# A change to a kernel

A Trainium2 kernel in raw Bass. Each change is traced through the code before it is run; then its result is given, and at the end why.

## The inputs

From the reference program:

~~~python
D_MODEL = 2048
BATCH = 1
SEQ = 256
DEPTH = 2
CHUNK = 64
QBLOCK = 128
N_A_LAYERS = DEPTH // 2
N_B_LAYERS = DEPTH - N_A_LAYERS
EXPAND = 2
W_A = EXPAND * D_MODEL
POOL_WINDOWS = (2, 4, 8, 16)
N_POOL_GROUPS = len(POOL_WINDOWS)
G_A = W_A // N_POOL_GROUPS
N_HEADS = 16
QK_NOPE = 128
QK_ROPE = 64
QK_HEAD = QK_NOPE + QK_ROPE
V_HEAD = 128
KV_LORA = 512
Q_LORA = 512
W_B = N_HEADS * V_HEAD
ROPE_THETA = 10000.0
EPS = 1e-6
DEPTH_2 = 1
HEAD_DIM = 64
A_HEADS = 16
A_KV_HEADS = 2
WINDOW = 128
BLOCK = 128
B_HEADS = 16
KV_RANK = 256
IDX_HEADS = 16
IDX_DIM = 64
TOPK_MAX = 256
NUM_BUCKETS = 32
MAX_DISTANCE = 128
D_FF = 5632
CONV_WIDTH = 3
NEG_INF = -1e30
IDX_SCALE = IDX_DIM ** -0.5 * IDX_HEADS ** -0.5
MIX_WIDTH = (A_HEADS + B_HEADS) * HEAD_DIM
A_Q = A_HEADS * HEAD_DIM
A_KV = A_KV_HEADS * HEAD_DIM
B_Q = B_HEADS * HEAD_DIM
I_Q = IDX_HEADS * IDX_DIM
IN_WIDTH = A_Q + 2 * A_KV + B_Q + KV_RANK + I_Q + IDX_DIM + IDX_HEADS
_drawn_inputs = setup_inputs
def setup_inputs(seed=0):
    out = dict(first_inputs(seed))
    for name, value in second_inputs(seed + 1).items():
        if name != "x":
            out[name + "_2"] = value
    return out
def setup_inputs(seed=0):
    import zlib
    import numpy as np
    out = dict(_drawn_inputs(seed))
    spreads = {}
    factors = {'a_norm_g': 3.294,
     'a_scale': 4.562,
     'kv_norm_g': 8.0,
     'kv_latent_g': 8.0,
     'k_norm_g': 8.0,
     'b_norm_g': 8.0,
     'b_q_latent_g': 8.0,
     'b_q_norm_g': 8.0,
     'norm_attn_2': 17.196,
     'attn_sinks_2': 64.0,
     'kv_norm_2': 64.0,
     'norm_ffn_2': 33.792,
     'conv_b_2': 62.104,
     'norm_final_2': 7.812,
     'b_mod_2': 3.54,
     'rel_bias_2': 8.0}
    for name, (base, spread) in spreads.items():
        noise = np.random.default_rng([zlib.crc32(name.encode()), seed]).standard_normal(out[name].shape)
        drawn = base * np.exp(spread * noise) if base else spread * noise
        out[name] = __import__('jax').numpy.asarray(drawn.astype(out[name].dtype))
    for name, factor in factors.items():
        out[name] = (out[name] * factor).astype(out[name].dtype)
    return out
~~~

## The kernel

This version passes the check below. Parts that the changes do not touch are left out, as marked.

~~~python
from contextlib import ExitStack
import numpy as np
import concourse.bass as bass
from concourse import mybir
F32 = mybir.dt.float32
F32R = mybir.dt.float32r
I32 = mybir.dt.int32
ALU = mybir.AluOpType
ACT = mybir.ActivationFunctionType
AX = mybir.AxisListType
P = 128
TOK = 256
HALVES = TOK // P
D = 2048
KD = D // P
EPS = 1e-6
NEG = -1e30
POOL_WINDOWS = (2, 4, 8, 16)
GROUPS = len(POOL_WINDOWS)
# ... lines 20 to 22 left out
HEADS = 16
NOPE, ROPE, VD, LORA = 128, 64, 128, 512
QK = NOPE + ROPE
CHUNK = 64
PAIRS = HEADS // 2
HD = 64
TILES = HEADS * HD // P
RANK = 256
# ... lines 31 to 36 stand in the diff
IDX_SCALE = HD ** -0.5 * HEADS ** -0.5
COL_QA, COL_KA, COL_VA, COL_QB, COL_C, COL_QI, COL_KW = 0, 1024, 1152, 1280, 2304, 2560, 3584
# ... lines 39 to 42 left out
RING = 4
AHEAD = 3
SLAB_K = 2
SLAB_N = 512
SLAB = SLAB_K * SLAB_N
SC = P + TOK
V_A_NORM, V_A_SCALE, V_KV_NORM, V_KV_LAT, V_B_NORM, V_Q_LAT = 0, 16, 48, 64, 68, 84
# ... lines 50 to 52 left out
TWO_PI_A = 6.28125
TWO_PI_B = float(np.float32(np.round((2 * np.pi - TWO_PI_A) * 2 ** 21) / 2 ** 21))
TWO_PI_C = float(2 * np.pi - TWO_PI_A - TWO_PI_B)
ROUND = 1.5 * 2 ** 23
PI_CLAMP = 3.1415925
def constants():
    q = np.arange(P)[:, None]
    parts = {}
    parts["ident"] = np.eye(P)
    parts["dup0"] = (np.arange(P)[:, None] == np.arange(P)[None] % HD)
    parts["dup1"] = (np.arange(P)[:, None] == HD + np.arange(P)[None] % HD)
    k0, k1 = np.arange(P)[None], np.arange(TOK)[None]
# ... lines 65 to 71 stand in the diff
    parts["rwindow"] = np.tile(np.array([1 / w for w in POOL_WINDOWS])[None], (P, 1))
    parts["inv_freq"] = np.tile(np.float32(10000.0) ** (-np.arange(0, ROPE, 2, dtype=np.float32) / np.float32(ROPE)), 4)[:, None]
# ... lines 74 to 76 left out
    exact = BUCKETS // 2
    large = exact + (np.log(np.maximum(n, 1).astype(np.float32) / exact) / np.log(128 / exact) * (BUCKETS - exact)).astype(np.int32)
# ... lines 79 to 85 stand in the diff
        at += a.shape[1]
    return np.ascontiguousarray(np.concatenate([a.astype(np.float32) for a in parts.values()], 1)), cols
SB_END = 229344
LOW, MOD_AT, W_AT, MID, H_AT, FAR = 16512, 73824, 82048, 114816, 148288, 181056
# ... lines 90 to 100 stand in the diff
        due = max(due, x + min(y - x, (n - a) * (y - x) // (b - a))) if n >= a else due
    return due
def ff_at(i):
    return FF_AT + (16 + 24 * (i - 1) if i else 0)
class Count:
    def __init__(self):
        self.k = 0
    def step(self, n=1):
        self.k += n
    def value(self, add=0):
        return self.k + add
    def total(self):
        return self.k
    def slot(self, ring):
        return self.k % ring
    def turn(self, ring, add=0):
        return self.k // ring + add
def two_block_kernel(nc, t, out, cols):
    fixed = ExitStack()
    with fixed:
# ... lines 121 to 128 left out
        def sem(name):
            return fixed.enter_context(nc.semaphore(name))
        low = home(LOW, MOD_AT)
# ... lines 132 to 138 stand in the diff
        rms_std = low("rms_std", [P, TOK])
        rms_inv = low("rms_inv", [P, TOK])
        mod = low("mod", [P, 6, KD])
# ... lines 142 to 148 stand in the diff
        sinks = low("sinks", [P, HEADS])
        x_sq = low("x_sq", [P, HALVES, 4])
# ... lines 151 to 153 left out
        mod_acc = home(MOD_AT, W_AT)("mod_acc", [P, D])
# ... lines 155 to 158 left out
        h_hi = h_sb("h_hi", [P, KD, TOK], F32R)
        h_lo = h_sb("h_lo", [P, KD, TOK], F32R)
        mod_sb = home(MOD_RAW_AT, SB_END)
        mod_raw = [mod_sb(f"mod_raw{s}", [P, 1024]) for s in range(MOD_RING)]
        def tab(name, a=0, b=None, rows=P):
            lo, hi = cols[name]
            return table[0:rows, lo + a:(hi if b is None else lo + b)]
        acc = [fixed.enter_context(nc.psum_tensor(f"acc{s}", [P, 4, TOK], F32)) for s in range(2)]
        sums = fixed.enter_context(nc.psum_tensor("sums", [P, 2, 512], F32))
        side = fixed.enter_context(nc.psum_tensor("side", [P, 2, 512], F32))
        rms_sum, lat_sum = sums[:, 0, 0:TOK], sums[:, 1, 0:TOK]
        acc_banks = [a[:, :, :].rearrange("p (b j) t -> p b (j t)", b=2) for a in acc]
        bias_lines = nc.dram_tensor("bias_lines", [2 * HEADS, P, SC], F32)
        pos = home(MOD_RAW_AT - 1024, MOD_RAW_AT)("pos", [P, TOK], I32)
        mid = home(MID, H_AT)
        x_tok = mid("x_tok", [P, HALVES, D])
        rows = [mid(f"vec_rows{s}", [P, P]) for s in range(4)]
        mid, far = home(MID, H_AT), home(FAR, MOD_RAW_AT - 1024)
        pool_hi = far("pool_hi", [P, 8, TOK], F32R)
        pool_lo = far("pool_lo", [P, 8, TOK], F32R)
        y_hi = far("y_hi", [P, 8, TOK], F32R)
        y_lo = far("y_lo", [P, 8, TOK], F32R)
# ... lines 181 to 186 stand in the diff
        gate_b = mid("gate_b", [P, HEADS, TOK])
        kq = [mid(f"kq{s}", [P, 4, TOK]) for s in range(2)]
# ... lines 189 to 193 left out
        mid = far = home(FAR, FAR + 16384)
# ... lines 195 to 206 left out
        kr_rot = far("kr_rot", [P, TOK])
# ... lines 208 to 214 stand in the diff
        q_hi = far("q_hi", [P, 4, TOK], F32R)
        q_lo = far("q_lo", [P, 4, TOK], F32R)
        m_kinv = far("m_kinv", [P, 2 * TOK])
        mid = home(MID, H_AT)
# ... lines 219 to 223 left out
        bias = far("bias", [P, HEADS, TOK])
# ... lines 225 to 243 left out
        mid, far = home(MID, H_AT), home(FAR, SB_END)
# ... lines 245 to 256 left out
        ident_in, table_in, vec_in, rel_in, pos_in, bias_in, bias_out, sinks_in = map(sem, (
            "ident_in", "table_in", "vec_in", "rel_in", "pos_in", "bias_in", "bias_out", "sinks_in"))
        rope_rows_in = sem("rope_rows_in")
        x_in = [sem(f"x_in{m}") for m in range(4)]
        const_set, x_turned, vec_turned, vec_ready, line_sum, line_ready = map(sem, (
            "const_set", "x_turned", "vec_turned", "vec_ready", "line_sum", "line_ready"))
# ... lines 263 to 268 left out
        y_hi_ready, y_lo_ready = map(sem, ("y_hi_ready", "y_lo_ready"))
        csilu_ready, mod_summed, mod_ready = map(sem, ("csilu_ready", "mod_summed", "mod_ready"))
        mod_landed = [sem(f"mod_landed{s}") for s in range(MOD_RING)]
        lat_sq, lat_stat, lat_std, lat_norm, lat_hi_ready, lat_lo_ready = map(sem, (
            "lat_sq", "lat_stat", "lat_std", "lat_norm", "lat_hi_ready", "lat_lo_ready"))
        angle_ready, trig_ready, kr_ready, kr_done = map(sem, ("angle_ready", "trig_ready", "kr_ready", "kr_done"))
        m_ksq, m_sq, m_swapped, m_folded, gate_ready, m_stat, m_std, m_recip, m_diag_ready, m_spread, m_kinv_ready, m_qk, m_score, m_max_ready, m_exp, m_prob_ready, \
# ... lines 276 to 282 stand in the diff
            att.append({n: sem(f"{kind}_{n}") for n in (
                "score", "max", "exp", "inv", "prob", "turned", "turned_in", "pv", "mix_hi", "mix_lo")})
        conv_silu_ready, f_hi_ready, f_lo_ready = map(sem, ("conv_silu_ready", "f_hi_ready", "f_lo_ready"))
        fin_ready, fin_turned, fin_inv = map(sem, ("fin_ready", "fin_turned", "fin_inv"))
        y_copied = sem("y_copied")
        y_scaled = [sem(f"y_scaled{m}") for m in range(4)]
        y_stored = sem("y_stored")
        dve_step = sem("dve_step")
        mod_used = sem("mod_used")
# ... lines 292 to 298 left out
        def f32(ap):
            return ap.bitcast(F32)
# ... lines 301 to 303 left out
        def _(sp):
            slabs = Count()
            def load(src, k, n):
                sp.wait_ge(lo_ready, slabs.value(1))
                s = slabs.slot(RING)
# ... lines 309 to 314 stand in the diff
            ident_cols = slice(*cols["ident"])
            assert ident_cols.start == 0
            sp.dma_start(table[:, ident_cols], t["consts"][:, ident_cols]).then_inc(ident_in, 16)
# ... lines 318 to 323 left out
            def pool_out(g):
                for m in range(4):
                    stream(a_out, G_A, g * G_A, m * SLAB_N)
            def late_vectors():
# ... lines 328 to 332 left out
                sp.dma_start(rows[3][0:3 * KF - P, :], taps[P:3 * KF, :]).then_inc(vec_in, 16)
                sp.dma_start(rows[3][3 * KF - P:4 * KF - P, :], t["conv_b_2"][0].rearrange("(r c) -> r c", c=P)).then_inc(vec_in, 16)
            for g in range(GROUPS):
                for half in range(2):
                    for r in range(0, D, SLAB_K * P):
                        load(a_in[bass.ds(r, SLAB_K * P), bass.ds(g * G_A + half * SLAB_N, SLAB_N)], SLAB_K, SLAB_N)
# ... lines 339 to 351 stand in the diff
            stream(t["b_w_in"][0], D, 0, 0)
# ... lines 353 to 372 left out
            for w in (t["w_uk_2"], t["w_uv_2"]):
                for r in range(RANK // P):
                    sp.wait_ge(lo_ready, slabs.value(1))
                    s = slabs.slot(RING)
# ... lines 377 to 382 stand in the diff
                        stream(t["w_out_2"][0], D // 2, r * (D // 2), i * 1024 + m * SLAB_N)
# ... lines 384 to 402 left out
        def _(gp):
            for row, swapped, g in ((V_KR, V_KRS, t["k_norm_g"]), (V_QR, V_QRS, t["b_q_norm_g"][0])):
                for rep in range(2):
                    gp.dma_start(rows[0][row:row + 1, rep * ROPE:(rep + 1) * ROPE], g[NOPE:QK].unsqueeze(0)).then_inc(rope_rows_in, 16)
                    for half in range(2):
                        lo = rep * ROPE + half * (ROPE // 2)
# ... lines 409 to 415 stand in the diff
            w_mod = t["w_mod_2"][0]
            loads = Count()
            for v in range(6):
                for j in range(MOD_TILES):
# ... lines 420 to 425 left out
                    if loads.total() == MOD_HELD + MOD_RING:
                        for m in range(1, 4):
                            gp.wait_ge(sq_ready, m + 1)
# ... lines 429 to 438 stand in the diff
                    pr, inv = prob[p % AHEAD], a_inv[p % AHEAD]
                    for half, (lo, hi) in enumerate(((0, P), (P, SC))):
# ... lines 441 to 449 stand in the diff
            slabs, done, macros, groups, lats = (Count() for _ in range(5))
            def split(n):
                for _ in range(n):
                    s = slabs.slot(RING)
                    act.wait_ge(raw_landed[s], slabs.turn(RING, 1) * 16)
                    act.wait_ge(slab_used, slabs.value(1))
                    act.activation(w_hi[s][:, :], raw[s][:, :], ACT.Copy).then_inc(hi_ready, 1)
                    slabs.step()
# ... lines 458 to 497 left out
            def h_part(j, shift=None, hi=h_hi):
                norms.step()
                act.wait_ge(norm_ready, norms.value())
                x = tmp[j // 2 % 2][:, j % 2 * 2:j % 2 * 2 + 2, :]
                if shift is None:
                    last = act.activation(hi[:, 2 * j:2 * j + 2, :], x, ACT.Copy)
                else:
                    for n in range(2):
                        c = 2 * j + n
                        last = act.activation(hi[:, c, :], x[:, n, :], ACT.Identity, bias=mod[:, shift, c:c + 1])
                last.then_inc(h_hi_ready, 1)
            def h_split(shift=None):
                for j in range(KD // 2):
                    h_part(j, shift)
# ... lines 512 to 522 left out
            act.activation(x_ms[:, :], x_ms[:, :], ACT.Sqrt, bias=eps[:, :], scale=1.0 / D).then_inc(std_ready, 1)
            split(RING - 1)
            act.wait_ge(vec_ready, 1)
            act.activation(silu_c[:, :], vec[:, V_C:V_C + KD], ACT.Silu).then_inc(csilu_ready, 1)
            h_split()
            pools = Count()
            def split_to(n):
                split(n - slabs.total())
            def pooled_hi(q):
                pools.step()
                act.wait_ge(pool_ready, pools.value())
                act.activation(pool_hi[:, 4 * q:4 * q + 4, :], tmp[q][:, :, :], ACT.Copy).then_inc(pool_hi_ready, 1)
# ... lines 535 to 566 stand in the diff
                for j in (2 * m, 2 * m + 1):
                    h_part(j, hi=hk_hi)
# ... lines 569 to 608 left out
            for m in range(4):
                split(8 if m < 3 else 6)
                if m == 3:
                    split_queries(2)
# ... lines 613 to 628 stand in the diff
                macros.step()
                act.wait_ge(m_pv, pairs.value(1))
                act.activation(vs[slot][:, :, :], acc[s][:, 2:4, :], ACT.Copy)
                act.activation(tmp[0][:, 0:2, :], acc[s][:, 0:2, :], ACT.Square).then_inc(m_ksq, 1)
# ... lines 633 to 701 left out
            m_hi(PAIRS - 1)
# ... lines 703 to 721 stand in the diff
            for i in range(3):
                for m in range(2):
# ... lines 724 to 734 stand in the diff
            s = product(8)
            taken(act.activation(proj[:, 24:28, :], acc[s][:, :, :], ACT.Copy))
# ... lines 737 to 739 left out
            def attention(kind):
                sm = att[kind]
                for step in range(TILES + 3):
# ... lines 743 to 752 left out
                    if step < TILES:
                        pr, a = prob[step % AHEAD], step % AHEAD
                        act.wait_ge(sm["max"], step + 1)
                        for half, (lo, hi) in enumerate(((0, P), (P, SC))):
                            for e in range(2):
                                last = act.activation(pr[:, e, lo:hi], pr[:, e, lo:hi], ACT.Exp,
                                                      bias=a_neg[a][:, half, e:e + 1], accum_out=a_sum[a][:, half, e:e + 1])
                        if kind == 0:
# ... lines 761 to 768 stand in the diff
                    act.wait_ge(idx_added, p - AHEAD + 1)
                act.activation(prob[p % AHEAD][:, :, :], acc_banks[p % 2][:, :, 0:SC], ACT.Relu).then_inc(idx_relu, 1)
            for o in ([kb[:, 4 * n:4 * n + 4, :] for n in range(2)], [vb_tok[:, n, :] for n in range(2)]):
                done.step(2)
                act.wait_ge(slab_used, done.value(RING))
# ... lines 774 to 825 left out
        def _(dve):
# ... lines 827 to 832 left out
            def link(ins):
                steps.step()
                ins.then_inc(dve_step, 1)
                dve.wait_ge(dve_step, steps.value())
# ... lines 837 to 851 left out
            def split(n):
                for _ in range(n):
                    s = slabs.slot(RING)
                    dve.wait_ge(hi_ready, slabs.value(1))
                    dve.tensor_tensor(w_lo[s][:, :], raw[s][:, :], f32(w_hi[s][:, :]), ALU.subtract).then_inc(lo_ready, 1)
                    slabs.step()
                    mod_tiles()
# ... lines 859 to 874 left out
            def col(c, n=1, rows=P):
                return vec[0:rows, c:c + n]
# ... lines 877 to 894 left out
            def norm_parts(first, gain, shift=None, inv=rms_inv[:, :], hi=h_hi, lo=h_lo):
                def part(j):
                    return tmp[j // 2 % 2][:, j % 2 * 2:j % 2 * 2 + 2, :]
                def scaled(j):
                    if first + j >= 4:
                        dve.wait_ge(h_lo_ready, first + j - 3)
                    for n in range(2):
                        c = 2 * j + n
                        if inv is not None:
                            last = dve.scalar_tensor_tensor(part(j)[:, n, :], xT[:, c, :], gain(c), inv, ALU.mult, ALU.mult)
                        else:
                            last = dve.tensor_scalar(part(j)[:, n, :], xT[:, c, :], gain(c), None, ALU.mult)
                    last.then_inc(norm_ready, 1)
                def low(j):
                    dve.wait_ge(h_hi_ready, first + j + 1)
                    c = 2 * j
                    if shift is None:
                        last = dve.tensor_tensor(lo[:, c:c + 2, :], part(j), f32(hi[:, c:c + 2, :]), ALU.subtract)
                    else:
                        for n in range(2):
                            last = dve.scalar_tensor_tensor(lo[:, c + n, :], part(j)[:, n, :], mod[:, shift, c + n:c + n + 1],
                                                            f32(hi[:, c + n, :]), ALU.add, ALU.subtract)
                    last.then_inc(h_lo_ready, 1)
                return scaled, low
            def norm(first, gain, shift=None, inv=rms_inv[:, :]):
                scaled, low = norm_parts(first, gain, shift, inv)
                scaled(0)
                scaled(1)
                for j in range(KD // 2):
                    low(j)
                    if j + 2 < KD // 2:
                        scaled(j + 2)
            sq_adds, squares = Count(), Count()
            def add_squares(m):
# ... lines 929 to 932 left out
                dve.tensor_tensor(tmp[0][:, :, :], tmp[0][:, :, :], tmp[1][:, :, :], ALU.add).then_inc(sq_added, 1)
            dve.wait_ge(vec_turned, 1)
            dve.tensor_copy(vec[:, :], side[:, 0, 0:V_ROWS]).then_inc(vec_ready, 1)
# ... lines 936 to 943 stand in the diff
                if scale is None:
                    taken(dve.tensor_tensor(xT[:, bass.ds(m, 4), :], acc[s][:, :, :], xT[:, bass.ds(m, 4), :], ALU.add))
                else:
                    for n in range(4):
                        x = flat(xT[:, bass.ds(m + n, 1), :])
                        last = dve.scalar_tensor_tensor(x, acc[s][:, n, :], mod[:, scale, bass.ds(m + n, 1)], x, ALU.mult, ALU.add)
                    taken(last)
            mods = Count()
            def take_mod(v):
                mods.step()
                dve.wait_ge(mod_summed, mods.value())
                m = flat(mod[:, bass.ds(v, 1), :])
                dve.tensor_tensor(m, side[:, 1, 0:KD], vec[:, bass.ds(v * KD + V_BMOD, KD)], ALU.add).then_inc(mod_ready, 1)
# ... lines 957 to 959 left out
            def split_to(n):
                split(n - slabs.total())
# ... lines 962 to 976 left out
            def pooled_lo(q):
# ... lines 978 to 980 left out
                dve.tensor_tensor(pool_lo[:, c, :], tmp[q][:, :, :], f32(pool_hi[:, c, :]), ALU.subtract).then_inc(pool_lo_ready, 1)
            def gate(g, q):
                s = product(4)
                for n in range(4):
# ... lines 985 to 997 stand in the diff
                    dve.wait_ge(acc_taken[macros.slot(2)], macros.turn(2, 2))
# ... lines 999 to 1009 stand in the diff
                pool(g, 0)
                split_to(at + 16)
                pooled_lo(0)
                split_to(at + 20)
# ... lines 1014 to 1026 stand in the diff
            scaled, low = norm_parts(8, lambda c: col(V_KV_NORM + c), inv=None, hi=hk_hi, lo=hk_lo)
# ... lines 1028 to 1035 stand in the diff
                scaled(2 * m + 1)
                split(1)
# ... lines 1038 to 1069 left out
            latent(kq[0], 4, V_KV_LAT, c_hi, c_lo)
            split(6)
# ... lines 1072 to 1093 stand in the diff
                dve.wait_ge(kr_ready, 1)
                dve.scalar_tensor_tensor(kr_rot[:, :], kr_raw[:, :], col(V_KR), cos[:, :], ALU.mult, ALU.mult)
                link(dve.scalar_tensor_tensor(kr_swap[:, :], kr_swap[:, :], col(V_KRS), sin[:, :], ALU.mult, ALU.mult))
                dve.tensor_tensor(kr_rot[:, :], kr_rot[:, :], kr_swap[:, :], ALU.add).then_inc(kr_done, 1)
            dve.wait_ge(line_sum, 1)
            dve.tensor_copy(lines[:, :], side[0:2 * HEADS, 1, 0:SC]).then_inc(line_ready, 1)
            for m in range(4):
# ... lines 1101 to 1108 stand in the diff
                if m >= 2:
# ... lines 1110 to 1207 left out
            dve.wait_ge(mod_ready, 6)
            dve.scalar_tensor_tensor(gain2[:, :], mod[:, 4, :], 1.0, col(V_NORM_FFN, KD), ALU.add, ALU.mult)
            for i in range(3):
                split(16)
# ... lines 1212 to 1220 stand in the diff
            split(2)
            done.step(8 + 2)
            macros.step(2)
            dve.wait_ge(side_done, 2)
# ... lines 1225 to 1228 left out
            def attention(kind):
# ... lines 1230 to 1246 left out
                def reciprocals(p):
# ... lines 1248 to 1251 left out
                    dve.reciprocal(a_inv[a][:, :, :], a_sum[a][:, :, :]).then_inc(sm["inv"], 1)
                def mix_low(p):
# ... lines 1254 to 1260 stand in the diff
                    if 0 <= step - 1 < TILES:
# ... lines 1262 to 1265 left out
            dve.tensor_copy(idx[:, 0:P], tab("causal_mask", P, TOK))
            link(dve.tensor_copy(idx[:, P:SC], tab("causal_mask")))
# ... lines 1268 to 1377 left out
        def _(pe):
# ... lines 1379 to 1382 left out
            def mm(o, lhsT, rhs, start=False, stop=False):
                return pe.matmul(o, lhsT, rhs, start=start, stop=stop, skip_group_check=True)
            def w_slot(k, n):
                s = slabs.slot(RING)
                hi = w_hi[s][:, 0:k * n].rearrange("p (k n) -> p k n", k=k)
                lo = w_lo[s][:, 0:k * n].rearrange("p (k n) -> p k n", k=k)
                pe.wait_ge(lo_ready, slabs.value(RING + 1))
                return hi, lo
            def set_free():
                s = macros.slot(2)
# ... lines 1393 to 1399 stand in the diff
                    if before:
                        before(s)
                    for i, (c0, rows) in enumerate(tiles):
                        o = a[0:rows, i, :]
                        for kk in range(k):
                            x = s * k + kk + x0
                            first = s == 0 and kk == 0 and i % 2 == 0
                            end = s == n_slabs - 1 and kk == k - 1 and (i % 2 == 1 or i == len(tiles) - 1)
# ... lines 1408 to 1413 stand in the diff
            def sum_squares(k_tiles, o, x, first, end):
# ... lines 1415 to 1449 left out
            def mod_sum():
                mods.step()
                pe.wait_ge(mod_used, mods.value() * MOD_TILES)
                if mods.total() > 1:
                    pe.wait_ge(mod_ready, mods.value())
# ... lines 1455 to 1460 stand in the diff
                    pe.wait_ge(pool_lo_ready, pools.value(s // 2 + 1))
# ... lines 1462 to 1484 stand in the diff
            def latent_sum(x, k):
                lats.step()
                pe.wait_ge(lat_sq, lats.value())
                sum_squares(k, lat_sum, x, True, True).then_inc(lat_stat, 1)
            def query_latent(s):
                h_ready(16)(s)
# ... lines 1491 to 1506 stand in the diff
            def m_keys(between=None):
                a = acc[set_free()]
                for s in range(2):
                    hi, lo = w_slot(2, 512)
# ... lines 1511 to 1616 left out
            mod_sum()
# ... lines 1618 to 1625 stand in the diff
            for n in range(2):
# ... lines 1627 to 1771 left out
    consts, cols = constants()
# ... lines 1773 to 1780 left out
~~~

## The check

Each version is built for the chip and then run in the instruction-level simulator with its race detector on. The run must end, and the outputs must be finite and agree with the reference within bounds. A version can fail by a data race, a semaphore race, a deadlock, NaN or inf, wrong values, a read of memory that it has not written, or a refusal by the build. The simulator fills memory that was never written with NaN and refuses most reads of bytes that still belong to an earlier tile.

## Change 1, to the kernel above

~~~diff
--- before.py
+++ after.py
@@ -31,6 +31,7 @@
 TOPK = 64
 WINDOW = 128
 BUCKETS = 32
+WINDOW_ROW, CAUSAL_ROW = 32, 64
 DFF = 5632
 KF = DFF // P
 FBLOCKS = DFF // 512
@@ -65,7 +66,6 @@
     parts["chunk_mask"] = np.concatenate([np.where(k0 // CHUNK <= q // CHUNK, 0, NEG),
                                           np.where(k1 // CHUNK <= (q + P) // CHUNK, 0, NEG)], 1)
     dist = q + P - k1
-    parts["window_mask"] = np.where((dist >= 0) & (dist < WINDOW), 0, NEG)
     parts["causal_mask"] = np.where(dist >= 0, 0, NEG)
     t = np.arange(PAD)
     parts["rcount"] = np.tile(np.concatenate([1 / np.minimum(t + 1, w) for w in POOL_WINDOWS])[None], (P, 1))
@@ -79,7 +79,13 @@
     bucket = np.where(n < exact, n, np.minimum(large, BUCKETS - 1))
     onehot = np.zeros((P, SC))
     onehot[bucket[n >= 0], np.arange(SC)[n >= 0]] = 1
+    onehot[WINDOW_ROW] = np.where((n >= 0) & (n < WINDOW), 0, NEG)
+    onehot[CAUSAL_ROW] = np.where(n >= 0, 0, NEG)
     parts["onehot"] = onehot
+    mask_rows = np.zeros((P, 2 * HEADS))
+    mask_rows[WINDOW_ROW, :HEADS] = 1
+    mask_rows[CAUSAL_ROW, HEADS:] = 1
+    parts["mask_rows"] = mask_rows
     cols, at = {}, 0
     for name, a in parts.items():
         cols[name] = (at, at + a.shape[1])
@@ -90,11 +96,13 @@
 MOD_RING = 3
 MOD_RAW_AT = SB_END - MOD_RING * 4096
 GROUP_AT = [0] + [40 + 56 * g for g in range(GROUPS)]
+GATE_AT = [16, 72, 128, 168]
+GATED_AT = [40, 96, 152, 192]
 MOD_TILES = 2 * KD
 KV_AT, PAIRS_AT, OUT_AT, IN2_AT, MIX_AT, FF_AT = 224, 273, 305, 337, 399, 431
-MOD_PACE = ((4, 0), (64, 32), (70, 32), (124, 64), (130, 64), (184, 96), (190, 96), (206, 106), (241, 106), (269, 128),
+MOD_PACE = ((16, 0), (62, 32), (74, 32), (122, 64), (134, 64), (188, 96), (202, 96), (214, 104), (241, 104), (268, 128),
             (279, 128), (333, 160), (343, 160), (383, 192))
-MOD_HELD = 106
+MOD_HELD = 104
 def mod_due(n):
     due = 0
     for (a, x), (b, y) in zip(MOD_PACE, MOD_PACE[1:]):
@@ -132,7 +140,7 @@
         xT = low("xT", [P, KD, TOK])
         raw = [low(f"raw{s}", [P, SLAB]) for s in range(RING)]
         tmp = [low(f"tmp{s}", [P, 4, TOK]) for s in range(2)]
-        table = low("table", [P, t["consts"].shape[1]])
+        table = low("table", [P, cols["mask_rows"][0]])
         vec = low("vec", [P, V_ROWS])
         ones = low("ones", [P, TOK])
         eps = low("eps", [P, 1])
@@ -142,7 +150,7 @@
         gain1 = low("gain1", [P, KD])
         gain2 = low("gain2", [P, KD])
         silu_c = low("silu_c", [P, KD])
-        rel = low("rel", [BUCKETS, 2 * HEADS])
+        rel = low("rel", [3 * BUCKETS, 2 * HEADS])
         lines = low("lines", [2 * HEADS, SC])
         cos = low("cos", [P, TOK])
         sin = low("sin", [P, TOK])
@@ -181,6 +189,7 @@
         gate_a = mid("gate_a", [P, 8, TOK])
         csum = mid("csum", [P, 4, PAD + TOK])
         first16 = mid("first16", [P, 4, PAD])
+        y_two = [(y_hi, y_lo), (mid("y_mid_hi", [P, 8, TOK], F32R), mid("y_mid_lo", [P, 8, TOK], F32R))]
         hk_hi = home(FAR, FAR + 16384)("hk_hi", [P, KD, TOK], F32R)
         hk_lo = home(MID, MID + 16384)("hk_lo", [P, KD, TOK], F32R)
         mid = home(MID, H_AT)
@@ -208,7 +217,7 @@
         kr_sq = far("kr_sq", [ROPE, TOK])
         qr = [far(f"qr{s}", [P, TOK]) for s in range(2)]
         vs = [far(f"vs{s}", [P, HALVES, 2 * VD]) for s in range(2)]
-        angle = [v[:, n, :] for v in vs for n in range(2)]
+        angle = [a[:, :] for a in (sin, cos, rms_std, rms_inv)]
         far = home(FAR + 16384, MOD_RAW_AT - 1024)
         c_hi = far("c_hi", [P, 4, TOK], F32R)
         c_lo = far("c_lo", [P, 4, TOK], F32R)
@@ -276,7 +285,7 @@
             m_turned, m_turned_in, m_pv, m_out_ready, m_mix_hi, mix_lo = map(sem, (
                 "m_ksq", "m_sq", "m_swapped", "m_folded", "gate_ready", "m_stat", "m_std", "m_recip", "m_diag_ready", "m_spread", "m_kinv_ready", "m_qk", "m_score", "m_max_ready",
                 "m_exp", "m_prob_ready", "m_turned", "m_turned_in", "m_pv", "m_out_ready", "m_mix_hi", "mix_lo"))
-        side_done, side_taken, bias_ready = map(sem, ("side_done", "side_taken", "bias_ready"))
+        side_done, side_taken = map(sem, ("side_done", "side_taken"))
         idx_dots, idx_relu, idx_added = map(sem, ("idx_dots", "idx_relu", "idx_added"))
         att = []
         for kind in ("win", "sel"):
@@ -309,6 +318,24 @@
                 sp.dma_start(raw[s][:, 0:k * n].rearrange("p (k n) -> p k n", k=k),
                              src.rearrange("(k p) n -> p k n", p=P)).then_inc(raw_landed[s], 16)
                 slabs.step()
+                n = slabs.total()
+                if PAIRS_AT < n <= PAIRS_AT + 2 * HEADS:
+                    bias_store(n - PAIRS_AT - 1)
+                if OUT_AT + 10 < n <= OUT_AT + 10 + HEADS:
+                    bias_load(0, n - OUT_AT - 11)
+            def bias_store(h):
+                if h == 0:
+                    sp.wait_ge(line_ready, 1)
+                sp.dma_start(bias_lines[h:h + 1, :, :], lines[h:h + 1, :].unsqueeze(1).broadcast_to([1, P, SC])).then_inc(bias_out, 16)
+            def bias_load(kind, h):
+                if h == 0:
+                    sp.wait_ge(bias_out, 16 * 2 * HEADS)
+                    if kind == 0:
+                        sp.wait_ge(mix_lo, PAIRS)
+                    else:
+                        sp.wait_ge(att[0]["max"], TILES)
+                sp.dma_start(bias[:, h, :], bass.AP(tensor=bias_lines, offset=(kind * HEADS + h) * P * SC + P - 1,
+                                                    ap=[[SC - 1, P], [1, TOK]])).then_inc(bias_in, 16)
             def stream(w, rows, row0, col0, n=SLAB_N):
                 for r in range(0, rows, SLAB_K * P):
                     load(w[bass.ds(row0 + r, SLAB_K * P), bass.ds(col0, n)], SLAB_K, n)
@@ -339,13 +366,14 @@
                         if slabs.total() == 2:
                             late_vectors()
                         if slabs.total() == RING:
-                            sp.dma_start(table[:, P:], t["consts"][:, P:]).then_inc(table_in, 16)
-                if g:
+                            sp.dma_start(table[:, P:], t["consts"][:, P:cols["mask_rows"][0]]).then_inc(table_in, 16)
+                if 0 < g < GROUPS - 1:
                     pool_out(g - 1)
                 for half in range(2):
                     stream(a_in, D, 0, g * G_A + (W_A + half * SLAB_N))
                 for half in range(2):
                     stream(a_group, G_A, g * G_A, half * SLAB_N)
+            pool_out(GROUPS - 2)
             pool_out(GROUPS - 1)
             stream(t["kv_w_a"], D, 0, 0)
             load(t["kv_w_a"][:, LORA:LORA + ROPE], KD, ROPE)
@@ -377,6 +405,8 @@
                     sp.dma_start(raw[s][:, :].rearrange("p (h d) -> p h d", d=HD),
                                  w[0, :, r * P:(r + 1) * P, :].rearrange("h p d -> p h d")).then_inc(raw_landed[s], 16)
                     slabs.step()
+            for h in range(HEADS):
+                bias_load(1, h)
             for r in range(2):
                 for i in range(2):
                     for m in range(2):
@@ -409,7 +439,8 @@
                         frm = NOPE + (1 - half) * (ROPE // 2)
                         gp.dma_start(rows[0][swapped:swapped + 1, lo:lo + ROPE // 2],
                                      g[frm:frm + ROPE // 2].unsqueeze(0)).then_inc(rope_rows_in, 16)
-            gp.dma_start(rel[:, :], t["rel_bias_2"][:, :]).then_inc(rel_in, 16)
+            gp.dma_start(rel[0:BUCKETS, :], t["rel_bias_2"][:, :]).then_inc(rel_in, 16)
+            gp.dma_start(rel[BUCKETS:3 * BUCKETS, :], t["consts"][BUCKETS:3 * BUCKETS, slice(*cols["mask_rows"])]).then_inc(rel_in, 16)
             gp.dma_start(pos[:, :], t["positions"][0:1, :].broadcast_to([P, TOK])).then_inc(pos_in, 16)
             gp.dma_start(sinks[:, :], t["attn_sinks_2"][0:1, :].broadcast_to([P, HEADS])).then_inc(sinks_in, 16)
             gp.wait_ge(csilu_ready, 1)
@@ -429,10 +460,6 @@
                             if m > 1:
                                 gp.wait_ge(sq_added, m - 1)
                             gp.tensor_tensor(k_sq[0][:, :, :], k_sq[0][:, :, :], k_sq[m][:, :, :], ALU.add).then_inc(sq_added, 1)
-            def bias_mask(kind, n):
-                gp.wait_ge(bias_in, 16 * (n + 1))
-                gp.tensor_tensor(bias[:, :, :], bias[:, :, :],
-                                 tab(kind).unsqueeze(1).broadcast_to([P, HEADS, TOK]), ALU.add).then_inc(bias_ready, 1)
             def scale(kind):
                 for p in range(TILES):
                     gp.wait_ge(att[kind]["inv"], p + 1)
@@ -441,9 +468,7 @@
                         for e in range(2):
                             last = gp.tensor_scalar(pr[:, e, lo:hi], pr[:, e, lo:hi], inv[:, half, e:e + 1], 1.0, ALU.mult, ALU.mult)
                     last.then_inc(att[kind]["prob"], 1)
-            bias_mask("window_mask", 0)
             scale(0)
-            bias_mask("causal_mask", 1)
             scale(1)
         @block.scalar
         def _(act):
@@ -535,32 +560,41 @@
             def gate_silu(q):
                 s = product(8)
                 taken(act.activation(gate_a[:, 4 * q:4 * q + 4, :], acc[s][:, :, :], ACT.Silu))
-            def y_split(q):
+            def y_split(g, q):
                 done.step(4)
                 act.wait_ge(acc_taken[macros.slot(2)], macros.turn(2, 2))
                 macros.step()
-                act.activation(y_hi[:, 4 * q:4 * q + 4, :], tmp[q][:, :, :], ACT.Copy).then_inc(y_hi_ready, 1)
+                hi = y_two[g == 2][0]
+                act.activation(hi[:, 4 * q:4 * q + 4, :], tmp[q][:, :, :], ACT.Copy).then_inc(y_hi_ready, 1)
             for g in range(GROUPS):
                 at = GROUP_AT[g]
                 if g:
                     split_to(at + 1)
-                    y_split(0)
+                    y_split(g - 1, 0)
                     split_to(at + 5)
-                    y_split(1)
+                    y_split(g - 1, 1)
                 split_to(at + 15)
                 pooled_hi(0)
                 split_to(at + 23)
                 pooled_hi(1)
-                done.step(32 if g else 16)
-                macros.step(6 if g else 2)
+                outs = 0 < g < GROUPS - 1
+                done.step(32 if outs else 16)
+                macros.step(6 if outs else 2)
                 for q in range(2):
-                    split_to(GROUP_AT[g + 1] - 12 + 8 * q)
+                    split_to(GATE_AT[g] + 12 + 8 * q)
                     gate_silu(q)
+                if g == 0:
+                    split_to(at + 38)
+                    act.wait_ge(angle_ready, 1)
+                    act.activation(sin[:, :], sin[:, :], ACT.Sin)
+                    act.activation(cos[:, :], cos[:, :], ACT.Sin).then_inc(trig_ready, 1)
+            split_to(GATED_AT[GROUPS - 1] + 1)
+            y_split(GROUPS - 1, 0)
+            split_to(GATED_AT[GROUPS - 1] + 5)
+            y_split(GROUPS - 1, 1)
+            done.step(16)
+            macros.step(4)
             at = GROUP_AT[GROUPS]
-            split_to(at + 1)
-            y_split(0)
-            split_to(at + 5)
-            y_split(1)
             sqrt_table()
             for m in range(4):
                 split_to(at + 9 + 4 * m)
@@ -613,16 +647,7 @@
                 done.step(8)
                 after_taken()
                 act.activation(gate_b[:, 4 * m:4 * m + 4, :], tmp[m % 2][:, :, :], ACT.Silu).then_inc(gate_ready, 1)
-                if m == 1:
-                    act.wait_ge(angle_ready, 1)
-                    act.activation(sin[:, :], angle[0], ACT.Sin)
-                    act.activation(cos[:, :], angle[1], ACT.Sin).then_inc(trig_ready, 1)
-            def bias_store(n):
-                h = slice(n * HEADS // 2, (n + 1) * HEADS // 2)
-                act.dma_start(bias_lines[h, :, :], lines[h, :].unsqueeze(1).broadcast_to([HEADS // 2, P, SC])).then_inc(bias_out, 16)
             latent_split(kq[0], q_hi, 4)
-            act.wait_ge(line_ready, 1)
-            bias_store(0)
             pairs = Count()
             def m_stage_k(slot):
                 s = product(2)
@@ -703,19 +728,10 @@
             split(1)
             done.step(32)
             macros.step(4)
-            def bias_load(n):
-                act.dma_start(bias[:, :, :], bass.AP(tensor=bias_lines, offset=n * HEADS * P * SC + P - 1,
-                                                     ap=[[SC - 1, P], [P * SC, HEADS], [1, TOK]])).then_inc(bias_in, 16)
             sqrt_table()
             for m in range(4):
                 split_to(OUT_AT + min(13 + 8 * m, 36))
                 square_added(m)
-                if m == 0:
-                    bias_store(1)
-                if m == 2:
-                    act.wait_ge(bias_out, 32)
-                    act.wait_ge(mix_lo, PAIRS)
-                    bias_load(0)
             sq_adds.step(2)
             root()
             h_split(0)
@@ -724,11 +740,8 @@
                     split(8)
                     s = product(8)
                     taken(act.activation(proj[:, bass.ds(i * 8 + m * 4, 4), :], acc[s][:, :, :], ACT.Copy))
-                if i == 0:
-                    bias_store(2)
             act.activation(tmp[0][:, 0:2, :], proj[:, T_C:T_C + 2, :], ACT.Square).then_inc(lat_sq, 1)
             lats.step()
-            bias_store(3)
             split(4)
             latent_split(tmp[1], lat_hi, 2)
             split(4)
@@ -761,8 +774,6 @@
                             last = act.activation(a_exp[a][:, :, :], a_gap[a][:, :, :], ACT.Exp)
                         last.then_inc(sm["exp"], 1)
             attention(0)
-            act.wait_ge(bias_out, 64)
-            bias_load(1)
             for p in range(TILES):
                 act.wait_ge(idx_dots, p + 1)
                 if p >= AHEAD:
@@ -936,8 +947,14 @@
             norms.step()
             dve.wait_ge(vec_ready, 1)
             dve.wait_ge(x_spread, 1)
-            norm(0, lambda c: col(V_A_NORM + c), inv=rms_sum)
-            split(RING - 1)
+            scaled, low = norm_parts(0, lambda c: col(V_A_NORM + c), inv=rms_sum)
+            scaled(0)
+            scaled(1)
+            for j in range(KD // 2):
+                low(j)
+                split(1)
+                if j + 2 < KD // 2:
+                    scaled(j + 2)
             link(dve.memset(csum[:, :, 0:PAD], 0.0))
             def add_product(n_slabs, m, scale=None):
                 s = product(n_slabs)
@@ -985,13 +1002,32 @@
                     last = dve.scalar_tensor_tensor(tmp[q][:, n, :], acc[s][:, n, :], col(V_A_SCALE + 8 * g + 4 * q + n),
                                                     gate_a[:, 4 * q + n, :], ALU.mult, ALU.mult)
                 taken(last)
-            def y_low(q):
+            def y_low(g, q):
                 ys.step()
                 dve.wait_ge(y_hi_ready, ys.value())
                 c = slice(4 * q, 4 * q + 4)
-                dve.tensor_tensor(y_lo[:, c, :], tmp[q][:, :, :], f32(y_hi[:, c, :]), ALU.subtract).then_inc(y_lo_ready, 1)
+                hi, lo = y_two[g == 2]
+                dve.tensor_tensor(lo[:, c, :], tmp[q][:, :, :], f32(hi[:, c, :]), ALU.subtract).then_inc(y_lo_ready, 1)
+            def rope_angles():
+                dve.wait_ge(pos_in, 16)
+                dve.wait_ge(table_in, 16)
+                link(dve.tensor_copy(angle[2], pos[:, :]))
+                link(dve.tensor_scalar(angle[2], angle[2], tab("inv_freq"), None, ALU.mult))
+                for n, quarter in ((0, 0.0), (1, 0.25)):
+                    link(dve.tensor_scalar(angle[3], angle[2], float(1 / (2 * np.pi)), quarter, ALU.mult, ALU.add))
+                    link(dve.tensor_scalar(angle[3], angle[3], ROUND, None, ALU.add))
+                    link(dve.tensor_scalar(angle[3], angle[3], -ROUND, None, ALU.add))
+                    link(dve.scalar_tensor_tensor(angle[n], angle[3], -TWO_PI_A, angle[2], ALU.mult, ALU.add))
+                    link(dve.scalar_tensor_tensor(angle[n], angle[3], -TWO_PI_B, angle[n], ALU.mult, ALU.add))
+                    link(dve.scalar_tensor_tensor(angle[n], angle[3], -TWO_PI_C, angle[n], ALU.mult, ALU.add))
+                    link(dve.tensor_scalar(angle[n], angle[n], quarter * float(2 * np.pi), None, ALU.add))
+                    last = dve.tensor_scalar(angle[n], angle[n], PI_CLAMP, -PI_CLAMP, ALU.min, ALU.max)
+                    if n == 0:
+                        link(last)
+                        split(4)
+                last.then_inc(angle_ready, 1)
             def gated(g):
-                at = GROUP_AT[g + 1]
+                at = GATED_AT[g]
                 split_to(at)
                 for _ in range(2):
                     done.step(8)
@@ -999,11 +1035,11 @@
                     macros.step()
                 gate(g, 0)
                 split_to(at + 2)
-                y_low(0)
+                y_low(g, 0)
                 split_to(at + 4)
                 gate(g, 1)
                 split_to(at + 6)
-                y_low(1)
+                y_low(g, 1)
             for g in range(GROUPS):
                 at = GROUP_AT[g]
                 split_to(at + 12)
@@ -1014,13 +1050,20 @@
                 pool(g, 1)
                 split_to(at + 24)
                 pooled_lo(1)
-                if g:
+                if g == 0:
+                    split_to(at + 26)
+                    rope_angles()
+                if 0 < g < GROUPS - 1:
                     for m in range(4):
                         split_to(at + 24 + 4 * m)
                         add_product(4, 4 * m)
-                        if (g, m) in ((1, 3), (2, 3)):
-                            take_mod(g - 1)
+                    take_mod(g - 1)
                 gated(g)
+            for m in range(4):
+                split_to(GATED_AT[GROUPS - 1] + 8 + 4 * m)
+                add_product(4, 4 * m)
+                if m == 0:
+                    take_mod(2)
             def added():
                 by = macros.total() - 1
                 dve.wait_ge(acc_taken[by % 2], by // 2 + 2)
@@ -1028,8 +1071,6 @@
             dve.wait_ge(y_lo_ready, ys.value())
             for m in range(4):
                 split_to(GROUP_AT[GROUPS] + 8 + 4 * m)
-                if m == 0:
-                    take_mod(2)
                 add_product(4, 4 * m)
                 added()
                 scaled(2 * m)
@@ -1072,22 +1113,6 @@
             dve.wait_ge(lat_lo_ready, 1)
             s = product(8)
             taken(dve.tensor_tensor(kq[0][:, :, :], acc[s][:, :, :], inv4, ALU.mult))
-            def rope_angles():
-                dve.wait_ge(pos_in, 16)
-                link(dve.tensor_copy(angle[2], pos[:, :]))
-                link(dve.tensor_scalar(angle[2], angle[2], tab("inv_freq"), None, ALU.mult))
-                for n, quarter in ((0, 0.0), (1, 0.25)):
-                    link(dve.tensor_scalar(angle[3], angle[2], float(1 / (2 * np.pi)), quarter, ALU.mult, ALU.add))
-                    link(dve.tensor_scalar(angle[3], angle[3], ROUND, None, ALU.add))
-                    link(dve.tensor_scalar(angle[3], angle[3], -ROUND, None, ALU.add))
-                    link(dve.scalar_tensor_tensor(angle[n], angle[3], -TWO_PI_A, angle[2], ALU.mult, ALU.add))
-                    link(dve.scalar_tensor_tensor(angle[n], angle[3], -TWO_PI_B, angle[n], ALU.mult, ALU.add))
-                    link(dve.scalar_tensor_tensor(angle[n], angle[3], -TWO_PI_C, angle[n], ALU.mult, ALU.add))
-                    link(dve.tensor_scalar(angle[n], angle[n], quarter * float(2 * np.pi), None, ALU.add))
-                    last = dve.tensor_scalar(angle[n], angle[n], PI_CLAMP, -PI_CLAMP, ALU.min, ALU.max)
-                    if n == 0:
-                        link(last)
-                last.then_inc(angle_ready, 1)
             def rope_keys():
                 dve.wait_ge(trig_ready, 1)
                 link(dve.tensor_scalar(sin[:, :], sin[:, :], tab("rope_sign"), None, ALU.mult))
@@ -1101,8 +1126,6 @@
                 split(8 if m < 3 else 6)
                 if m == 3:
                     split_queries(2)
-                if m == 1:
-                    rope_angles()
                 if m == 2:
                     rope_keys()
                 s = product(8)
@@ -1212,9 +1235,9 @@
                 done.step(16)
                 macros.step(2)
             split(4)
-            take_mod(5)
             latent(tmp[1], 2, V_KV_NORM2, lat_hi, lat_lo, src=lambda n: proj[:, T_C + n, :], inv=cos)
             split(4)
+            take_mod(5)
             dve.wait_ge(side_done, 1)
             dve.tensor_copy(flat(ka_dup[:, :, :]), side[:, 0, :])
             dve.tensor_copy(flat(va_tok[:, :, :]), side[:, 1, 0:TOK]).then_inc(side_taken, 1)
@@ -1254,7 +1277,7 @@
                     dve.wait_ge(sm["mix_hi"], p + 1)
                     c = p + kind * TILES
                     dve.tensor_tensor(h_lo[:, c, :], sums[:, p % 2, 0:TOK], f32(h_hi[:, c, :]), ALU.subtract).then_inc(sm["mix_lo"], 1)
-                dve.wait_ge(bias_ready, kind + 1)
+                dve.wait_ge(bias_in, 16 * HEADS * (kind + 1))
                 for step in range(TILES + 3):
                     if step < TILES:
                         softmax(step)
@@ -1393,7 +1416,7 @@
                 pe.wait_ge(acc_taken[s], macros.turn(2, 1))
                 macros.step()
                 return s
-            def gemm(n_slabs, x_hi, x_lo, tiles, k=SLAB_K, n=SLAB_N, before=None, x0=0):
+            def gemm(n_slabs, x_hi, x_lo, tiles, k=SLAB_K, n=SLAB_N, before=None, x0=0, between=None):
                 a = acc[set_free()]
                 for s in range(n_slabs):
                     hi, lo = w_slot(k, n)
@@ -1408,6 +1431,8 @@
                             mm(o, hi[:, kk, c0:c0 + rows], x_hi[:, x, :], start=first)
                             mm(o, hi[:, kk, c0:c0 + rows], x_lo[:, x, :])
                             last = mm(o, lo[:, kk, c0:c0 + rows], x_hi[:, x, :], stop=end)
+                        if between and i < len(tiles) - 1:
+                            between(s)
                     last.then_inc(slab_used, 1)
                     slabs.step()
             four = [(i * P, P) for i in range(4)]
@@ -1455,6 +1480,23 @@
                 for n in range(KD):
                     last = mm(side[:, 1, n:n + 1], mod_acc[:, n * P:(n + 1) * P], ones[:, 0:1], start=n == 0, stop=n == KD - 1)
                 last.then_inc(mod_summed, 1)
+            def mod_columns(first):
+                mods.step()
+                at = Count()
+                def between(s):
+                    n = at.total()
+                    if s < first or n == KD:
+                        return
+                    if n == 0:
+                        pe.wait_ge(mod_used, mods.value() * MOD_TILES)
+                        pe.wait_ge(mod_ready, mods.value())
+                        if mods.total() > 3:
+                            pe.wait_ge(line_ready, 1)
+                    last = mm(side[:, 1, n:n + 1], mod_acc[:, n * P:(n + 1) * P], ones[:, 0:1], start=n == 0, stop=n == KD - 1)
+                    if n == KD - 1:
+                        last.then_inc(mod_summed, 1)
+                    at.step()
+                return between
             pools, ys = Count(), Count()
             def pooled(s):
                 if s % 2 == 0:
@@ -1462,23 +1504,24 @@
             def gated(s):
                 if s % 2 == 0:
                     pe.wait_ge(y_lo_ready, ys.value(s // 2 + 1))
-            def pool_out(sum_after=None):
+            def pool_out(g, sums_at=()):
+                hi, lo = y_two[g == 2]
+                between = mod_columns(0) if sums_at else None
                 for m in range(4):
-                    gemm(4, y_hi, y_lo, four, before=gated)
-                    if m == sum_after:
-                        mod_sum()
+                    gemm(4, hi, lo, four, before=gated, between=between if m in sums_at else None)
                 ys.step(2)
             for g in range(GROUPS):
                 for m in range(2):
                     gemm(8, h_hi, h_lo, four, before=h_ready(0))
-                if g:
-                    pool_out(sum_after=g)
+                if 0 < g < GROUPS - 1:
+                    pool_out(g - 1, sums_at=(2, 3))
                 for m in range(2):
                     gemm(8, h_hi, h_lo, four)
                 for m in range(2):
                     gemm(4, pool_hi, pool_lo, four, before=pooled)
                 pools.step(2)
-            pool_out()
+            pool_out(GROUPS - 2, sums_at=(0, 1))
+            pool_out(GROUPS - 1)
             gemm(8, hk_hi, hk_lo, four, before=h_ready(8))
             norm_sums([k_sq[0]], 3)
             gemm(1, hk_hi, hk_lo, [(0, ROPE)], k=KD, n=ROPE)
@@ -1491,16 +1534,14 @@
                 if s == 3:
                     latent_sum(kq[1], 4)
             gemm(8, h_hi, h_lo, four, before=query_latent)
-            pe.wait_ge(rel_in, 16)
+            pe.wait_ge(rel_in, 32)
             pe.wait_ge(table_in, 16)
             pe.wait_ge(mod_ready, 4)
-            mm(side[0:2 * HEADS, 1, 0:SC], rel[:, :], tab("onehot", rows=BUCKETS), start=True, stop=True).then_inc(line_sum, 1)
-            for i in range(2):
-                for m in range(2):
-                    gemm(8, h_hi, h_lo, four)
+            mm(side[0:2 * HEADS, 1, 0:SC], rel[0:CAUSAL_ROW + 1, :], tab("onehot", rows=CAUSAL_ROW + 1), start=True, stop=True).then_inc(line_sum, 1)
+            for m in range(3):
+                gemm(8, h_hi, h_lo, four)
+            gemm(8, h_hi, h_lo, four, between=mod_columns(2))
             latent_sum(kq[1], 4)
-            pe.wait_ge(line_ready, 1)
-            mod_sum()
             pairs, heads = Count(), Count()
             pe.wait_ge(lat_lo_ready, 1)
             pe.wait_ge(kr_done, 1)
@@ -1618,8 +1659,7 @@
             for i in range(3):
                 for m in range(2):
                     gemm(8, h_hi, h_lo, four, before=h_ready(24))
-            mod_sum()
-            gemm(8, h_hi, h_lo, four, before=lambda s: s == 2 and latent_sum(tmp[0], 2))
+            gemm(8, h_hi, h_lo, four, before=lambda s: s == 2 and latent_sum(tmp[0], 2), between=mod_columns(0))
             by = macros.total() - 2
             pe.wait_ge(acc_taken[by % 2], by // 2 + 2)
             pe.wait_ge(mod_ready, 7)
~~~

### Trace

1. Hunks in order.
- Constants: `WINDOW_ROW, CAUSAL_ROW = 32, 64`; `window_mask` goes; `onehot` gains two mask rows; `mask_rows` [128, 32] is the last part.
- `GATE_AT`, `GATED_AT`, new `MOD_PACE`, `MOD_HELD = 104`.
- `table` ends before `mask_rows`; `rel` has 96 rows.
- New y pair in `mid`; `angle` aliases `sin, cos, rms_std, rms_inv`; `bias_ready` goes.
- SP: `bias_store` and `bias_load` per head inside `load`; `pool_out(2)` moves late; kind 1 loads follow `w_uv`.
- GpSimd: second `rel` DMA; `bias_mask` goes.
- ACT: `y_split(g, q)`, new counts, Sin in group 0, bias DMAs go.
- DVE: first norm interleaved with `split(1)`, `y_low(g, q)`, early `rope_angles`, moved `take_mod`, wait on `bias_in`.
- PE: `between`, `mod_columns` on `side[:, 1]`, `pool_out(g, sums_at)`, K = 65 bias matmul.

2. Slab order. SP loads: g0 16+16+8 = 40; g1 56, to 96; g2 56, to 152; g3 40, to 192; two `pool_out` of 16, to 224 = `KV_AT`. Gate gemms start at 16, 72, 128, 168 = `GATE_AT`; groups end at 40, 96, 152, 192 = `GATED_AT`. PE follows the same order. ACT `done` per group: 16 or 32, gates 16, `y_split` 8; after g3, 16 plus four macros for `pool_out(2)`. DVE adds those four products in the new loop. The counts agree.

3. First norm on DVE. Before: `split(RING - 1)`, 3 slabs; now 8 calls of `split(1)`. Can DVE block on `hi_ready`? The hidden starting values follow from the printed waits: `wait_ge(lo_ready, slabs.value(RING + 1))` for PE slab 0 is met by split 0 if `lo_ready` starts at 4; then `slab_used` starts at 4 (`done.value(RING)`), and ACT split n needs PE slab n−4.
- ACT: `split(RING - 1)` (hi 0, 1, 2), Silu, `h_split()` (parts 0 to 7), then `split_to(at + 15)`. Hi 3 comes only after `h_part(7)`.
- DVE: scaled 0, 1; low0, split0, scaled2; low1, split1, scaled3; low2, split2, scaled4; low3, split3.
- `dve.wait_ge(hi_ready, slabs.value(1))` at split3 asks for 4.
- `norm_ready` so far: the `norms.step()` before the norm matches one earlier increment, then scaled 0 to 4 add five. ACT `h_part(4)` passes; `h_part(5)` needs `scaled(5)`.
- `scaled(5)` stands after split3 in DVE's stream (j = 3: `low(3)`, `split(1)`, `scaled(5)`).

4. Test of step 3. Is hi 3 produced earlier? The ACT lines are context, unchanged: `split(RING - 1)`, `act.wait_ge(vec_ready, 1)`, Silu, `h_split()`, with no split between. ACT lines 512 to 522 are left out and could hold earlier splits. The old DVE code did `split(RING - 1)` after the norm, and ACT cannot pass split 3 without PE: split 4 needs `slab_used` from PE slab 0, which needs `h_ready(0)`. So before `h_split()` ACT makes at most 4 hi slabs. Take the most favourable case, 4: DVE passes split3, scaled5, low4, then split4 needs `hi_ready` 5, from an ACT split after `h_part(7)`. `h_part(6)` needs `scaled(6)`, which follows split4. The cycle then closes one trip later. Does `hi_ready` start offset? In steady state `lo = raw − hi` needs hi n before lo n, and `slabs.value(1)` = n+1 is exactly that count with a zero start. A preset of k would let lo n run without hi n, which the passing code could not survive. For no cycle, splits up to j = 5 (before `scaled(7)`) need 6 hi slabs before `h_part(7)`; a ring of 4 written before `h_split()` cannot give 6. DVE lines 837 to 851 and 877 to 894 are left out; earlier DVE splits would only raise the requested count. The Trainium skill, page "PSUM — Partial Sum Buffer", states that the ScalarE and VectorE queues are strict FIFO, so neither engine steps past its wait. ACT waits on `norm_ready`, DVE waits on `hi_ready`, and each holds the other's increment.

5. One alternative: the DVE name `split` could take a cap elsewhere. Its printed body is `for _ in range(n)` with the wait, the subtract and `mod_tiles()`; no later redefinition is printed before the norm. Likewise ACT `h_split` is printed whole and holds only `h_part(j, shift)`. The cycle stands on every schedule.

6. What runs before the cycle that could fail sooner? `table[:, P:]` against `consts[:, P:cols["mask_rows"][0]]`: both end at the same column. `rel[32:96]` from `consts[32:96, mask_rows]` is 64×32 on both sides, DRAM to SBUF on GpSimd, legal. `rel_in` gets two DMAs and PE waits for the full 32. `mod_due` is 0 until slab 16, so `mod_tiles()` adds nothing in splits 0 to 7. No early fault shows here.

7. Space at build. `low` shrinks by 256 columns (`window_mask` gone, `mask_rows` excluded); `rel` stays 128 bytes a partition. The `mid` region holds 148288 − 114816 = 33472 bytes. `gate_a` 8192, `csum` 4·(PAD+256)·4, `first16` 4·PAD·4, new pair 16384. `PAD` is left out; with the largest window, 16: 8192 + 4352 + 256 + 16384 = 29184, which leaves 4288 bytes. That holds if `mid` was fresh at `home(MID, H_AT)`, which the printed line shows, with `pool_*` and `y_*` in `far`. It fits.

8. Operands. Bias matmul: `rel[0:65, :]` and `onehot` rows 0:65, both from partition 0, 384 output columns within a bank. Rows 33 to 63 are written zeros. `bias_store` source `lines[h:h+1]` keeps its partition in dim 0; the broadcast is on the source. `bias_load` reaches offset 127 + 127·383 + 255 = 49023 < 49152. In `load`, `n` is reassigned after its last use. Each is legal.

9. Later places, unreached. `rope_angles` writes `rms_std`, `rms_inv` after `pos_in` and `table_in`, with `link` between dependent steps; earlier users are left out. `mod_columns`: three calls a slab, 12 per four-slab gemm, 24 ≥ 16 over two, 18 from slab 2 of eight. Its `start` clears only `side` bank 1. `bias_out` ends at 16·32 = 512, `bias_in` is waited at 256 and 512, and kind 1 loads wait `att[0]["max"]`, so counts do not mix. The y pair for g = 2 lies apart from the one g = 3 writes.

10. Weighing. The build checks in steps 7 and 8 close, and step 6 finds no earlier fault. The ACT–DVE cycle in the first norm is certain on every schedule and is met within the first slabs. The forecast is a deadlock: DVE on `hi_ready` at split3 (or split4), ACT on `norm_ready` in `h_split()`.

Verdict before the run: it deadlocks (chance of passing: 3 in 100).

### Result

The version deadlocked.

~~~text
DeadlockException: Deadlock detected!
simulate(): machine quiescent with 20 timeline(s) still parked — deadlock:
  core 0 I-1694: parked on SemWait { wait: SyncWait { sync_type: semaphore, id: 221, ant_name: Some("mod_used"), wait_mode: sem_ge_imm, wait_value: Some(1), wait_reg: None }, receive_overhead_ns: 8 }
  core 0 I-220: parked on SemWait { wait: SyncWait { sync_type: semaphore, id: 105, ant_name: Some("lo_ready"), wait_mode: sem_ge_imm, wait_value: Some(9), wait_reg: None }, receive_overhead_ns: 0 }
  core 0 I-2213: parked on SemWait { wait: SyncWait { sync_type: semaphore, id: 137, ant_name: Some("norm_ready"), wait_mode: sem_ge_imm, wait_value: Some(6), wait_reg: None }, receive_overhead_ns: 8 }
  core 0 I-5074: parked on SemWait { wait: SyncWait { sync_type: semaphore, id: 104, ant_name: Some("hi_ready"), wait_mode: sem_ge_imm, wait_value: Some(5), wait_reg: None }, receive_overhead_ns: 7 }
[cut]
~~~

## Trying a fix

Steps 3 and 4 found this cycle: DVE is parked on `hi_ready` 5, ACT on `norm_ready` 6 in its unsplit `h_split()`. The repair must make ACT alternate `h_part(j)` with `split(1)`, keeping the interleaved norm on DVE. The message is cut.

~~~diff
--- before.py
+++ after.py
@@ -550,5 +550,7 @@
             act.wait_ge(vec_ready, 1)
             act.activation(silu_c[:, :], vec[:, V_C:V_C + KD], ACT.Silu).then_inc(csilu_ready, 1)
-            h_split()
+            for j in range(KD // 2):
+                h_part(j)
+                split(1)
             pools = Count()
             def split_to(n):
~~~

The split after `h_part(j)` waits at most for PE slab j, which needs `low(j)` and earlier splits, while `h_part(j + 1)` needs only `scaled(j + 1)` from DVE's previous trip. So no cycle remains. ACT likely reaches 12 slabs, below `split_to(at + 15)`, so later counts stand. The main risk is a later fault in hidden lines: the angle aliases, the new y pair or the bias loads, never reached so far. Chance of passing: 77 in 100.

The patched version passed the check.

The pass confirms that ACT's alternation ends the cycle and keeps DVE's interleaved norm; it was not run on a chip. It cures the fault, but orders a little more than the cycle needs: by the likely counts only slabs 4 to 6 are needed, before `h_part(5)` to `h_part(7)` in turn, yet after `h_part(0)` to `h_part(3)` ACT's next part already waits behind a split that needs a PE slab. The try's "must" is therefore too strong: full alternation is one repair among others. "likely reaches 12 slabs" rests on a left-out starting count. The later hunks passed together, none alone.

## Why change 1 failed

The rule comes from the code: each engine's waits run in program order, so two waits never clear when the increment that each needs stands behind the other. In the earlier kernel DVE's `split(RING - 1)` came after the whole norm, so no `scaled` stood behind a wait for a hi slab that ACT makes only after `h_split()`. A chip would hang too (not run): the Trainium skill, page "Debugging Trainium Hangs", names unsatisfiable semaphore waits as a cause.

The trace in hindsight. Steps 3 and 4 decided it: six or more hi slabs are needed before `h_part(7)`, and at most four exist.

Step 3, "at split3 asks for 4": the message shows 5, likely because each engine makes one split in left-out lines. "Hi 3 comes only after `h_part(7)`" is then off by one: four hi slabs, 0 to 3, were made, and slab 4 is the late one. "(hi 0, 1, 2)" is off in the same way: ACT's `split(RING - 1)` likely ends at slab 3. DVE's "split0" to "split3" in the norm are likely slabs 1 to 4. "matches one earlier increment" was a guess; the parked wait for 6, after `scaled(0)` to `scaled(4)`, likely means none. Step 4, "closes one trip later", likely fails: with an earlier DVE split the cycle closes at j = 3, and "6 hi slabs" becomes 7.

Steps 3 and 4 rested on left-out starting counts, step 7 on a guessed `PAD`. The patched version keeps everything in steps 6 to 9 and passed, which settles for the simulator that those places hold no fault the check finds.

To carry over. When a change interleaves a consumer's new waits into a loop that also feeds the producing engine, lay both instruction streams side by side and check that each awaited increment is issued before any wait of the producer for an increment that stands behind the new wait in the consumer's stream.
